# A change to a kernel

A Trainium2 kernel in Tile for eight cores. Each change is traced through the code before it is run; then its result is given, and at the end why.

## The reference

~~~python
import functools
import jax, jax.numpy as jnp
from jax import lax
import numpy as np
D_MODEL = 1024
BATCH = 1
SEQ = 256
DEPTH = 2
N_MIXERS = 2
N_SUB = 3
EPS = 1e-6
HG_KDIM = 128
HG_HEADS = D_MODEL // HG_KDIM
HG_VDIM = D_MODEL // HG_HEADS
HG_F = HG_HEADS * HG_KDIM
HG_CHUNK = 64
GM_FFN = 6 * D_MODEL
GM_HALF = GM_FFN // 2
GM_GROUPS = 8
GM_GDIM = GM_HALF // GM_GROUPS
GM_CHUNK = 128
D_FF = ((8 * D_MODEL // 3 + 127) // 128) * 128
N_HGRN = (DEPTH + 1) // 2
N_GMLP = DEPTH // 2
kernel_name = "hybrid_hgrn2_gmlp_macaron_adaln"
def rms_norm(h, g):
    hf = h.astype(jnp.float32)
    y = hf * lax.rsqrt(jnp.mean(hf * hf, axis=-1, keepdims=True) + EPS)
    return (y * g.astype(jnp.float32)).astype(h.dtype)
def layer_norm(h, g, b):
    hf = h.astype(jnp.float32)
    mu = jnp.mean(hf, axis=-1, keepdims=True)
    d = hf - mu
    y = d * lax.rsqrt(jnp.mean(d * d, axis=-1, keepdims=True) + EPS)
    return (y * g.astype(jnp.float32) + b.astype(jnp.float32)).astype(h.dtype)
def swiglu(h, w_in, w_out):
    a, b = jnp.split(h @ w_in, 2, axis=-1)
    return (jax.nn.silu(a) * b) @ w_out
def hgrn2_mix(h, w_in, w_out, out_norm, lb):
    B, S, _ = h.shape
    f32 = jnp.float32
    proj = h @ w_in
    q, f, i, g = jnp.split(proj, [HG_F, 2 * HG_F, 2 * HG_F + D_MODEL], axis=-1)
    q = jax.nn.silu(q.astype(f32))
    fx = f.astype(f32)
    log_f = jnp.logaddexp(jnp.log(lb), jnp.log1p(-lb) + jax.nn.log_sigmoid(fx))
    k = (1.0 - lb) * jax.nn.sigmoid(-fx)
    nc = S // HG_CHUNK
    def to_chunks(t, d):
        return t.reshape(B, nc, HG_CHUNK, HG_HEADS, d).transpose(1, 0, 3, 2, 4)
    qc = to_chunks(q, HG_KDIM)
    kc = to_chunks(k, HG_KDIM)
    vc = to_chunks(i.astype(f32), HG_VDIM)
    bc = jnp.cumsum(to_chunks(log_f, HG_KDIM), axis=3)
    causal = jnp.tril(jnp.ones((HG_CHUNK, HG_CHUNK), bool))[:, :, None]
    def step(state, inp):
        qb, kb, vb, bb = inp
        o_inter = jnp.einsum('bhtk,bhkv->bhtv', qb * jnp.exp(bb), state)
        diff = bb[:, :, :, None, :] - bb[:, :, None, :, :]
        decay = jnp.exp(jnp.where(causal, diff, -jnp.inf))
        scores = jnp.einsum('bhtk,bhtsk,bhsk->bhts', qb, decay, kb)
        o_intra = jnp.einsum('bhts,bhsv->bhtv', scores, vb)
        b_last = bb[:, :, -1:, :]
        k_dec = kb * jnp.exp(b_last - bb)
        new_state = state * jnp.exp(b_last[:, :, 0, :, None]) + jnp.einsum('bhsk,bhsv->bhkv', k_dec, vb)
        return new_state, o_inter + o_intra
    state0 = jnp.zeros((B, HG_HEADS, HG_KDIM, HG_VDIM), f32)
    _, o = lax.scan(step, state0, (qc, kc, vc, bc))
    o = o.transpose(1, 0, 3, 2, 4).reshape(B, S, HG_HEADS, HG_VDIM)
    gate = jax.nn.silu(g.astype(f32)).reshape(B, S, HG_HEADS, HG_VDIM)
    o = rms_norm(o, out_norm) * gate
    return o.reshape(B, S, D_MODEL).astype(h.dtype) @ w_out
def gmlp_mix(h, w_in, b_in, ln_g, ln_b, w_s, b_s, w_out):
    B, S, _ = h.shape
    z = jax.nn.gelu(h @ w_in + b_in)
    u, v = jnp.split(z, 2, axis=-1)
    v = layer_norm(v, ln_g, ln_b)
    nc = S // GM_CHUNK
    vc = v.reshape(B, nc, GM_CHUNK, GM_GROUPS, GM_GDIM)
    ws = w_s * jnp.tril(jnp.ones((GM_CHUNK, GM_CHUNK), w_s.dtype))[None]
    vm = jnp.einsum('gts,bnsgc->bntgc', ws, vc) + b_s.T[None, None, :, :, None]
    return (u * vm.reshape(B, S, GM_HALF)) @ w_out
def sublayer(x, fn, pre_g, post_g, shift, scale, gate, res_w):
    h = rms_norm(x, pre_g) * (1.0 + scale) + shift
    return x + res_w * gate * rms_norm(fn(h), post_g)
def setup_float32(seed: int = 0) -> dict:
    key = jax.random.key(0)
    ks = jax.random.split(key, 24)
    f32 = jnp.float32
    def nrm(k, shape, s):
        return s * jax.random.normal(k, shape, f32)
    return {
        "x": nrm(ks[0], (BATCH, SEQ, D_MODEL), 1.0),
        "c": nrm(ks[1], (BATCH, D_MODEL), 1.0),
        "ada_w": nrm(ks[2], (DEPTH, D_MODEL, 3 * N_SUB * D_MODEL), 0.5 * D_MODEL ** -0.5),
        "ada_b": nrm(ks[3], (DEPTH, 3 * N_SUB * D_MODEL), 0.02),
        "norm_pre": 1.0 + nrm(ks[4], (DEPTH, N_SUB, D_MODEL), 0.02),
        "norm_post": 1.0 + nrm(ks[5], (DEPTH, N_SUB, D_MODEL), 0.02),
        "ffn_w_in": nrm(ks[6], (DEPTH, 2, D_MODEL, 2 * D_FF), D_MODEL ** -0.5),
        "ffn_w_out": nrm(ks[7], (DEPTH, 2, D_FF, D_MODEL), D_FF ** -0.5),
        "hg_w_in": nrm(ks[8], (N_HGRN, D_MODEL, 2 * HG_F + 2 * D_MODEL), D_MODEL ** -0.5),
        "hg_w_out": nrm(ks[9], (N_HGRN, D_MODEL, D_MODEL), D_MODEL ** -0.5),
        "hg_out_norm": 1.0 + nrm(ks[10], (N_HGRN, HG_VDIM), 0.02),
        "hg_lb": nrm(ks[11], (DEPTH + 1, HG_F), 0.1),
        "gm_w_in": nrm(ks[12], (N_GMLP, D_MODEL, GM_FFN), D_MODEL ** -0.5),
        "gm_b_in": nrm(ks[13], (N_GMLP, GM_FFN), 0.02),
        "gm_ln_g": 1.0 + nrm(ks[14], (N_GMLP, GM_HALF), 0.02),
        "gm_ln_b": nrm(ks[15], (N_GMLP, GM_HALF), 0.02),
        "gm_w_s": nrm(ks[16], (N_GMLP, GM_GROUPS, GM_CHUNK, GM_CHUNK), GM_CHUNK ** -0.5),
        "gm_b_s": 1.0 + nrm(ks[17], (N_GMLP, GM_GROUPS, GM_CHUNK), 0.02),
        "gm_w_out": nrm(ks[18], (N_GMLP, GM_HALF, D_MODEL), GM_HALF ** -0.5),
    }
def reference_float32(x, c, ada_w, ada_b, norm_pre, norm_post, ffn_w_in, ffn_w_out,
              hg_w_in, hg_w_out, hg_out_norm, hg_lb,
              gm_w_in, gm_b_in, gm_ln_g, gm_ln_b, gm_w_s, gm_b_s, gm_w_out):
    B = x.shape[0]
    lb_all = jnp.cumsum(jax.nn.softmax(hg_lb.astype(jnp.float32), axis=0), axis=0)
    cond = jax.nn.silu(c)
    for i in range(DEPTH):
        mod = (cond @ ada_w[i] + ada_b[i]).reshape(B, 3 * N_SUB, D_MODEL)[:, :, None, :]
        j = i // N_MIXERS
        if i % N_MIXERS == 0:
            mixer = functools.partial(hgrn2_mix, w_in=hg_w_in[j], w_out=hg_w_out[j],
                                      out_norm=hg_out_norm[j], lb=lb_all[i])
        else:
            mixer = functools.partial(gmlp_mix, w_in=gm_w_in[j], b_in=gm_b_in[j], ln_g=gm_ln_g[j],
                                      ln_b=gm_ln_b[j], w_s=gm_w_s[j], b_s=gm_b_s[j], w_out=gm_w_out[j])
        fns = (functools.partial(swiglu, w_in=ffn_w_in[i, 0], w_out=ffn_w_out[i, 0]),
               mixer,
               functools.partial(swiglu, w_in=ffn_w_in[i, 1], w_out=ffn_w_out[i, 1]))
        res_ws = (0.5, 1.0, 0.5)
        for s in range(N_SUB):
            x = sublayer(x, fns[s], norm_pre[i, s], norm_post[i, s],
                         mod[:, 3 * s], mod[:, 3 * s + 1], mod[:, 3 * s + 2], res_ws[s])
    return x
_drawn_inputs = setup_float32
def setup_float32(seed=0):
    import zlib
    import numpy as np
    out = dict(_drawn_inputs(seed))
    spreads = {}
    factors = {'norm_pre': 4.254,
     'norm_post': 5.616,
     'hg_out_norm': 7.929,
     'hg_lb': 8.0,
     'gm_b_in': 8.0,
     'gm_ln_g': 8.0,
     'gm_ln_b': 8.0,
     'gm_b_s': 8.0}
    for name, (base, spread) in spreads.items():
        noise = np.random.default_rng([zlib.crc32(name.encode()), seed]).standard_normal(out[name].shape)
        drawn = base * np.exp(spread * noise) if base else spread * noise
        out[name] = __import__('jax').numpy.asarray(drawn.astype(out[name].dtype))
    for name, factor in factors.items():
        out[name] = (out[name] * factor).astype(out[name].dtype)
    return out
def setup_inputs():
    return {k: jnp.asarray(v).astype(jnp.bfloat16) for k, v in setup_float32(0).items()}
def reference(**inputs):
    out = reference_float32(**{k: v.astype(jnp.float32) for k, v in inputs.items()})
    return jax.tree.map(lambda v: v.astype(jnp.bfloat16), out)
~~~

## The kernel

This version passes the check below. Parts that the changes do not touch are left out, as marked.

~~~python
import ml_dtypes
import numpy as np
import concourse.bass as bass
from concourse import mybir
BF = mybir.dt.bfloat16
F32 = mybir.dt.float32
I32 = mybir.dt.int32
ACTF = mybir.ActivationFunctionType
OP = mybir.AluOpType
AX = mybir.AxisListType
ALL = ("core_a", "core_b", "hbm")
EPS = 1e-6
RSQRT_MAGIC = float(0x5F3759DF)
NCH = 8
FF = 352
KT = (128, 128, 96)
GC = 384
# ... lines 18 to 20 left out
def input_shard_spec():
    return {
# ... lines 23 to 27 left out
        "gm_ln_g": (None, ALL),
        "gm_ln_b": (None, ALL),
        "gm_w_s": (None, ALL, None, None),
        "gm_b_s": (None, ALL, None),
        "gm_w_out": (None, ALL, None),
    }
def _tables():
# ... lines 35 to 38 left out
    M = np.zeros((n, 8, n), np.float32)
    for l in range(7):
# ... lines 41 to 45 left out
        M[:, l] = same & right & (s < mid)
    G[:, 7] = s > t
    G[:, 8] = s <= t
    M[:, 7] = s == t
    ident = np.eye(n, dtype=np.float32)
    tri = (s <= t).astype(np.float32)
    stat = (t // 8 == s // 8) / 1024.0
    tab = np.concatenate([ident, tri, stat, G.reshape(n, -1), M.reshape(n, -1)], axis=1)
    return tab.astype(ml_dtypes.bfloat16)
def kernel(tc, ins, outs):
    nc = tc.nc
    x, out = ins["x"], outs[0]
    pid = nc.sync.partition_id()
    tab_d = nc.inline_tensor(_tables(), name="tables")
    E = mybir.EngineType
    pe, act, dve, pool, sp = nc.tensor, nc.scalar, nc.vector, nc.gpsimd, nc.sync
    with (
        tc.sbuf_pool(name="cst", bufs=1) as cp,
        tc.sbuf_pool(name="wts", bufs=1) as wp,
        tc.sbuf_pool(name="xch", bufs=1) as xp,
        tc.sbuf_pool(name="wk", bufs=2) as wk,
        tc.psum_pool(name="ps", bufs=1) as pp,
    ):
# ... lines 69 to 78 stand in the diff
        ):
            sems = list(cc.sems)
            last = [None]
            def mm(*a, **k):
                last[0] = pe.matmul(*a, **k)
            def tr(*a, **k):
                last[0] = pe.transpose(*a, **k)
            def send(dst, src, **pat):
                sem = sems.pop()
# ... lines 88 to 99 stand in the diff
                src = ins["ada_w"][i // 3, :, (i % 3) * 3072:(i % 3 + 1) * 3072]
                if eng is not None:
                    eng.dma_start(out=ada[i][:], in_=src)
# ... lines 103 to 116 stand in the diff
            adab = [cp.tile([72, 128], BF, name=f"adab{l}") for l in range(2)]
            sp.dma_start(out=adab[0][:], in_=ins["ada_b"][0].rearrange("(c d) -> c d", d=128))
            lbn = cp.tile([128, 3, 128], BF, name="lbn")
            sp.dma_start(out=lbn[:], in_=ins["hg_lb"].rearrange("(o a) b -> o a b", o=1).broadcast_to([128, 3, 128]))
            w_in = {}
            w_out = {}
            def load_ffn(i):
                l, j = i // 2, i % 2
                wi = wp.tile([128, NCH, 2, FF], BF, name=f"wi{i}", tag="wi", bufs=2)
                for k in range(NCH):
                    bulk(wi[:, k], ins["ffn_w_in"][l, j, k * 128:(k + 1) * 128, :]
                         .rearrange("p (a e) -> p a e", a=2)[:, :, bass.ds(pid * FF, FF)])
                w_in[i] = wi
                wo = wp.tile([128, 3, 1024], BF, name=f"wo{i}", tag="wo", bufs=2)
                for k in range(3):
                    for q in range(2):
# ... lines 133 to 138 stand in the diff
            sp.dma_start(out=onm[:], in_=ins["hg_out_norm"][0].rearrange("(p o) -> p o", o=1))
            hwi = wp.tile([128, NCH, 4, 128], BF, name="hwi")
            for k in range(NCH):
                bulk(hwi[:, k], ins["hg_w_in"][0, k * 128:(k + 1) * 128, :]
                     .rearrange("p (f e) -> p f e", f=4)[:, :, bass.ds(pid * 128, 128)])
            for q in range(2):
                n = 17 * 64
# ... lines 146 to 151 stand in the diff
            load_ffn(2)
            load_ada(4)
            gwi = wp.tile([128, NCH, 2, GC], BF, name="gwi")
# ... lines 155 to 172 stand in the diff
                    bulk(gwo[:, k, q * 512:(q + 1) * 512], ins["gm_w_out"][0, k * 128:(k + 1) * 128, q * 512:(q + 1) * 512])
            load_ada(5)
            load_ffn(3)
            ident = tab[:, 0:128]
            tri = tab[:, 128:256]
            Gt = tab[:, 384:384 + 9 * 128]
            Mt = tab[:, 384 + 9 * 128:384 + 17 * 128].rearrange("p (l t) -> p l t", t=128)
            onesV = cp.tile([128, 128], BF, name="onesV")
            dve.memset(onesV[:], 1.0 / 128)
            ones1 = cp.tile([128, 128], BF, name="ones1")
            dve.memset(ones1[:], 1.0)
            epsc = cp.tile([128, 1], F32, name="epsc")
            dve.memset(epsc[:], EPS)
            nhalf = cp.tile([128, 1], F32, name="nhalf")
            dve.memset(nhalf[:], -0.5)
            def act_tables(name):
                act.preload_act_table_set(name)
            SILU, LN_EXP, GELU = "silu_and_others", "natural_log_exp_and_others", "gelu_apprx_tanh_and_others"
            identf = cp.tile([128, 128], F32, name="identf")
            statf = cp.tile([128, 128], F32, name="statf")
            act_tables(LN_EXP)
            ce = cp.tile([128, 1], F32, name="ce")
            act.activation(ce[:], c_sb[:], ACTF.Exp, scale=-1.0)
            dve.tensor_scalar(ce[:], ce[:], 1.0, None, OP.add)
            dve.reciprocal(ce[:], ce[:])
            cond = cp.tile([128, 1], BF, name="cond")
            dve.tensor_tensor(cond[:], ce[:], c_sb[:], OP.mult)
            dve.tensor_copy(statf[:], tab[:, 256:384])
            dve.tensor_copy(identf[:], ident)
            def warm(dst, n):
                for _ in range(n):
                    mm(dst, ident, ident, start=True, stop=True)
            def ada_mm(i):
                ps = pp.tile([128, 24], F32, name="ps_ada", tag="st")
                for j in range(24):
                    mm(ps[:, j:j + 1], ada[i][:, j * 128:(j + 1) * 128], cond[:], start=True, stop=True)
                sb = wk.tile([128, 24], F32, name="ada_sb")
                act.copy(sb[:], ps[:])
                send(modb[i][:], sb[:], repeat="R p f -> S p R f")
            def rows_to_cols(src, rows, name):
                ps = pp.tile([128, rows], BF, name="ps_rt", tag="st")
                tr(ps[:], src, tab[0:rows, 0:rows])
                sb = cp.tile([128, rows], F32, name=name)
                dve.tensor_copy(sb[:], ps[:])
                return sb
            coefs = {}
            def mods_dve(i):
                eng = dve if i == 0 else pool
                red = wk.tile([128, 24], F32, name="mods_r")
                dve.tensor_reduce(red[:], modb[i][:].rearrange("p r j -> p j r"), AX.X, OP.add)
                m = cp.tile([128, 24], F32, name=f"mods{i}")
                eng.tensor_tensor(m[:], red[:], adabT[i // 3][:, (i % 3) * 24:(i % 3 + 1) * 24], OP.add)
                ac = wk.tile([128, 2, NCH], F32, name="ac")
                eng.tensor_scalar(m[:, 8:16], m[:, 8:16], 1.0, None, OP.add)
                eng.tensor_tensor(ac[:, 0, :], m[:, 8:16], prmT[:, i * 8:i * 8 + 8], OP.mult)
                eng.tensor_tensor(ac[:, 1, :], m[:, 16:24], prmT[:, 48 + i * 8:56 + i * 8], OP.mult)
                coefs[i] = [ac, m[:, 0:8]]
# ... lines 230 to 236 stand in the diff
                ps = pp.tile([128, 2, 128], F32, name="ps_ac", tag="st")
                for j in range(2):
                    mm(ps[:, j, :], acb[:, j].rearrange("p t c -> p (t c)"), identf[:], start=True, stop=True)
                tb = wk.tile([128, 2, 128], F32, name="act")
                act.copy(tb[:], ps[:])
                coefs[i] = (tb[:, 0, :], coefs[i][1], tb[:, 1, :])
            def bc_ch(ap):
                return ap.unsqueeze(2).broadcast_to([128, NCH, 16])
            def row_sq(src, ss):
                jk = wk.tile([128, 128], BF, name="c_sq")
                act.activation(jk[:], src, ACTF.Square, accum_out=ss)
            def tok_mean(ss, n, name):
                ps = pp.tile([128, n], F32, name="ps_st", tag="st")
                mm(ps[:], statf[:], ss, start=True, stop=True)
                return ps
            def rsqrt(v, name):
                y = wk.tile([128, 1], F32, name=name)
                pool.tensor_tensor(y[:], v, nhalf[:], OP.pow)
# ... lines 255 to 308 stand in the diff
                n = len(parts)
                def unit(kt):
                    for b in range(2):
                        for d in range(4):
                            mm(po[b][:, d, :], lhs(kt, b * 4 + d), rhs(kt), start=(kt == 0 and d == 0), stop=(kt == n - 1 and d == 3), skip_group_check=True)
                        if kt < n - 1:
                            continue
                        o_v = po[b][:].rearrange("p c (s t) -> p s t c", t=16)
                        s_v = src[:, :, :, b * 4:b * 4 + 4]
                        if b == 0:
                            dve.tensor_copy(s_v, o_v)
                        else:
                            act.copy(s_v, o_v)
                    if kt == n - 1:
                        send(a2a[s][h][:], src[:].rearrange("p s t c -> p s (t c)"), rearrange="R p S f -> S p R f")
                return [lambda kt=kt: unit(kt) for kt in range(n)]
            def ffn_units(i, s, h):
                hv = h_now[h]
                hid = [wk.tile([128, 128], BF, name=f"hid{j}") for j in range(3)]
                pab = [None] * 3
                def w_unit(j, ab):
                    n = KT[j]
                    if ab == 0:
                        pab[j] = pp.tile([128, 2, 128], F32, name="ps_ab", tag=f"ab{j}")
                    p = pab[j]
                    if j == 0 and ab == 0:
                        warm(p[:, 0, :], 30 if s == 0 and h == 0 else 8)
                    for k in range(NCH):
                        mm(p[0:n, ab, :], w_in[i][:, k, ab, j * 128:j * 128 + n], hv(k), start=(k == 0), stop=(k == NCH - 1))
                def post(j):
                    n, p = KT[j], pab[j]
                    e = wk.tile([128, 128], F32, name="f_e")
                    act.activation(e[0:n, :], p[0:n, 0, :], ACTF.Silu)
                    dve.tensor_tensor(hid[j][0:n, :], e[0:n, :], p[0:n, 1, :], OP.mult)
                o = emit_out(s, h, lambda kt, ch: w_out[i][0:KT[kt], kt, ch * 128:(ch + 1) * 128],
                             lambda kt: hid[kt][0:KT[kt], :], KT)
                u = {f"{'ab'[ab]}{j}": (lambda j=j, ab=ab: w_unit(j, ab)) for j in range(3) for ab in range(2)}
                u.update({f"p{j}": (lambda j=j: post(j)) for j in range(3)})
                u.update({f"w{j}": o[j] for j in range(3)})
                return u
            def hg_setup_b():
                e = hg_keep["e"]
                sm = cp.tile([128, 128], F32, name="lb_s")
                dve.tensor_tensor(sm[:], e[:, 0, :], e[:, 1, :], OP.add)
                dve.tensor_tensor(sm[:], sm[:], e[:, 2, :], OP.add)
                dve.reciprocal(sm[:], sm[:])
                lb = cp.tile([128, 128], F32, name="lb_n")
                dve.tensor_tensor(lb[:], e[:, 0, :], sm[:], OP.mult)
                oml = cp.tile([128, 128], F32, name="oml_n")
                dve.tensor_scalar(oml[:], lb[:], -1.0, 1.0, OP.mult, OP.add)
# ... lines 359 to 361 left out
                dve.tensor_tensor(lbl[:], oml[:], lbh[:], OP.subtract)
                hg_keep["hl"] = (lb, lbh, lbl)
            def hg_setup_c():
                lb, lbh, lbl = hg_keep["hl"]
                ps = pp.tile([128, 128], F32, name="ps_lb", tag="st")
                mm(ps[:, 0:1], lbh[:], ident[:, 0:1], start=True, stop=False)
                mm(ps[:, 0:1], lbl[:], ident[:, 0:1], start=False, stop=True)
                omt = cp.tile([128, 1], F32, name="omt")
                dve.tensor_copy(omt[:], ps[:, 0:1])
                onf = cp.tile([128, 1], F32, name="onf")
                dve.tensor_copy(onf[:], onm[:])
                hg_keep["c"] = (lb, omt, onf)
                adabT[1] = rows_to_cols(adab[1][:], 72, "adabT1")
            def hg_units(s, h):
                lb, omt, onf = hg_keep["c"]
                t = {}
                hv = h_now[h]
                def u_hc():
                    t["hc"] = wk.tile([128, NCH, 128], BF, name="h_contig")
                    contig(s - 1, h, t["hc"])
                def u_nat():
                    pfi = pp.tile([128, 2, 128], F32, name="ps_fi", tag="ab0")
                    warm(pfi[:, 0, :], 8)
                    for k in range(NCH):
                        mm(pfi[:], t["hc"][:, k, :], hwi[:, k, 1:3, :], start=(k == 0), stop=(k == NCH - 1))
                    e = wk.tile([128, 128], F32, name="hg_e", tag="b6")
                    act.activation(e[:], pfi[:, 0, :], ACTF.Exp, scale=-1.0)
                    dve.tensor_scalar(e[:], e[:], BIG, None, OP.min)
                    r = wk.tile([128, 128], F32, name="hg_r", tag="b7")
                    dve.tensor_tensor(r[:], e[:], lb[:], OP.mult)
                    ln1 = wk.tile([128, 128], F32, name="hg_ln1", tag="f_e")
                    act.activation(ln1[:], e[:], ACTF.Ln, bias=1.0)
                    act.activation(r[:], r[:], ACTF.Ln, bias=1.0)
                    t.update(r=r, ln1=ln1, pfi=pfi)
                def u_nat2():
                    r, ln1, pfi = t["r"], t["ln1"], t["pfi"]
                    ln = wk.tile([128, 128], F32, name="hg_ln")
                    dve.tensor_tensor(ln[:], r[:], ln1[:], OP.subtract)
                    hi = wk.tile([128, 128], BF, name="hg_hi")
                    dve.tensor_copy(hi[:], ln[:])
# ... lines 402 to 503 left out
                u = dict(hc=u_hc, nat=u_nat, nat2=u_nat2, v=u_v, r3=u_r3, x=u_x, gt=u_g, q=lambda: u_tr(0), g=lambda: u_tr(1), f=lambda: u_tr(2), arg=u_arg, qkg=u_qkg,
                         sc=u_sc, ho=u_ho, hn=u_hn)
                (u["out"],) = emit_out(
                    s, h, lambda kt, ch: hwo[:, ch * 128:(ch + 1) * 128], lambda kt: t["oh"][:], (128,))
                return u
            gm = {}
            def gm_setup(i):
                if i == 0:
                    gm["bu"] = rows_to_cols(gbu[:], 3, "gm_bu")
                    ps = pp.tile([128, 128], BF, name="ps_wsT", tag="st")
                    tr(ps[:], gws[:], ident)
                    wsT = cp.tile([128, 128], BF, name="wsT")
                    dve.tensor_tensor(wsT[:], tri, ps[:], OP.mult)
                    gm["wsT"] = wsT
                    return
                ps2 = pp.tile([1, 128], F32, name="ps_wsum", tag="st")
                mm(ps2[:], ones1[:, 0:1], gm["wsT"][:], start=True, stop=True)
# ... lines 521 to 525 left out
                dve.tensor_tensor(wsl[:], wsr[:], wsh[:], OP.subtract)
                gm["rows"] = (wsh, wsl)
            def gm_units(s, h):
                t = {}
                hv = h_now[h]
                def u_hc():
                    t["hc"] = wk.tile([128, NCH, 128], BF, name="h_contig")
                    contig(s - 1, h, t["hc"])
                def u_v():
                    pv = pp.tile([128, GC], F32, name="ps_v", tag="ab0")
                    warm(pv[:, 0:128], 10)
                    for k in range(NCH):
                        mm(pv[:], t["hc"][:, k, :], gwi[:, k, 1, :], start=(k == 0), stop=False)
                    mm(pv[:], ones1[0:1, :], gbv[:], start=False, stop=True)
                    t["pv"] = pv
                def u_vg():
                    pv = t["pv"]
                    vg = wk.tile([128, GC], BF, name="gm_vg", tag="b0")
                    act.activation(vg[:], pv[:], ACTF.Gelu_apprx_tanh)
                    st = wk.tile([128, 6], F32, name="gm_bn")
                    dve.bn_stats(st[:], vg[:])
# ... lines 547 to 549 left out
                    dve.memset(tp[:, 0:1], float(GC))
                    dve.tensor_copy(tp[:, 1:2], mv[:, 0:1])
                    dve.tensor_scalar(tp[:, 2:3], mv[:, 1:2], float(GC), None, OP.mult)
                    send(lnst[h][:], tp[:], repeat="R p f -> S p R f")
                    t["vg"] = vg
                def u_u(j):
                    if j == 0:
                        t["pu"] = pp.tile([128, 3, 128], F32, name="ps_u", tag="ab1")
                        t["uT"] = wk.tile([128, 3, 128], BF, name="gm_uT", tag="b3")
                    pu, uT = t["pu"], t["uT"]
                    for k in range(NCH):
                        mm(pu[:, j, :], gwi[:, k, 0, j * 128:(j + 1) * 128], hv(k), start=(k == 0), stop=(k == NCH - 1))
                def u_ug():
                    for j in range(3):
                        act.activation(t["uT"][:, j, :], t["pu"][:, j, :], ACTF.Gelu_apprx_tanh, bias=gm["bu"][:, j:j + 1])
                def u_b():
                    wsh, wsl = gm["rows"]
                    t["psp"] = pp.tile([128, 3, 128], F32, name="ps_sp", tag="ab2")
                    for j in range(3):
                        gl = glb[:, j * 128:(j + 1) * 128]
                        mm(t["psp"][:, j, :], gl, wsh[:], start=(j == 0), stop=False, skip_group_check=True)
                        mm(t["psp"][:, j, :], gl, wsl[:], start=False, stop=False, skip_group_check=True)
                        mm(t["psp"][:, j, :], ones1[0:1, :], gbs[:], start=False, stop=False, skip_group_check=True)
                def u_ln():
                    mv = wk.tile([128, 2], F32, name="gm_mv2")
                    dve.bn_aggr(mv[:], lnst[h][:].rearrange("p r f -> p (r f)"))
                    dve.tensor_scalar(mv[:, 1:2], mv[:, 1:2], EPS, None, OP.add)
                    rs = rsqrt(mv[:, 1:2], "gmr")[:]
                    vh = wk.tile([128, GC], BF, name="gm_vh", tag="b5")
                    dve.scalar_tensor_tensor(vh[:], t["vg"][:], mv[:, 0:1], glg[:], OP.subtract, OP.mult)
                    wr = wk.tile([128, 128], BF, name="gm_wr")
                    dve.tensor_scalar(wr[:], gm["wsT"][:], rs, None, OP.mult)
                    t.update(vh=vh, wr=wr)
                def u_sp():
                    hid = wk.tile([128, 3, 128], BF, name="gm_hid", tag="b6")
                    for j in range(3):
                        mm(t["psp"][:, j, :], t["vh"][:, j * 128:(j + 1) * 128], t["wr"][:], start=False, stop=True, skip_group_check=True)
                        dve.tensor_tensor(hid[:, j, :], t["uT"][:, j, :], t["psp"][:, j, :], OP.mult)
                    t["hid"] = hid
                u = dict(hc=u_hc, v=u_v, vg=u_vg, ug=u_ug, u0=lambda: u_u(0), u1=lambda: u_u(1), u2=lambda: u_u(2), b=u_b, ln=u_ln, sp=u_sp)
                o = emit_out(s, h, lambda kt, ch: gwo[:, kt, ch * 128:(ch + 1) * 128], lambda kt: t["hid"][:, kt, :], (128,) * 3)
                u.update(o0=o[0], o1=o[1], o2=o[2])
                return u
            xb = [cp.tile([128, 128], BF, name=f"xb{h}") for h in range(2)]
            def chain_segs(s, h):
                t = {}
                C = coefs[s][2]
                v_old, v_new = vsq[h][s % 2], vsq[h][(s + 1) % 2]
                def c_y():
                    py = pp.tile([128, 128], F32, name="ps_y", tag=f"y{h}")
                    for r in range(8):
# ... lines 601 to 636 stand in the diff
                    dve.tensor_tensor(xa[:], xres[h][:], coefs[s + 1][0], OP.mult)
# ... lines 638 to 644 stand in the diff
                    mm(pt[:], t["hs"][:], ident, start=True, stop=True)
# ... lines 646 to 700 stand in the diff
~~~

## The check

Each version is built for the chip and then run in the instruction-level simulator with its race detector on. The run must end, and the outputs must be finite and agree with the reference within bounds. A version can fail by a data race, a semaphore race, a deadlock, NaN or inf, wrong values, a read of memory that it has not written, or a refusal by the build. The simulator fills memory that was never written with NaN and refuses most reads of bytes that still belong to an earlier tile. Tile gives a tile its slot at its first write; tiles of one tag take their slots in the order in which the code first writes them, while other ready work may be reordered; a deadlock over slots is found when the kernel is built.

## Change 1, to the kernel above

~~~diff
--- before.py
+++ after.py
@@ -69,10 +69,9 @@
         a2a = [[xp.tile([128, 8, 128], BF, name=f"a2a{s}{h}") for h in range(2)] for s in range(6)]
         agb = [[xp.tile([128, 8, NCH, 16], BF, name=f"ag{s}{h}") for h in range(2)] for s in range(6)]
         modb = [xp.tile([128, 8, 24], F32, name=f"mod{i}") for i in range(6)]
-        ag0 = [xp.tile([128, 8, NCH, 16], BF, name=f"agx{h}") for h in range(2)]
         lnst = [xp.tile([128, 8, 3], F32, name=f"lnst{h}") for h in range(2)]
         shared = [t[:] for p in a2a for t in p] + [t[:] for p in agb for t in p]
-        shared += [t[:] for t in modb + ag0 + lnst]
+        shared += [t[:] for t in modb + lnst]
         with (
             tc.collective(replica_groups=[list(range(8))], shared_outs=shared, sems=34) as cc,
             tc.manual_schedule(engines={E.PE, E.Activation, E.DVE, E.Pool, E.SP}),
@@ -88,12 +87,23 @@
                 inc = cc.remote_dma_broadcast_einops(dst, src, remote_sem=sem, **pat)
                 cc.wait_inc(sem, inc, acquire=[dst])
             flow = []
+            queue = []
             def bulk(dst, src):
+                if lazy[0]:
+                    queue.append((dst, src))
+                    return
                 d = sp.dma_start(out=dst, in_=src)
                 if len(flow) >= WINDOW and len(flow) > FREE:
                     tc.add_manual_dep(d.ins, flow[-WINDOW].ins.name, mybir.DependencyInfo(
                         mybir.DependencyClass.Sync, mybir.DependencyReason.DATA), reason="load window")
                 flow.append(d)
+            lazy = [False]
+            def pump(n):
+                for dst, src in queue[:n]:
+                    d = sp.dma_start(out=dst, in_=src)
+                    tc.add_manual_dep(d.ins, last[0].ins.name, mybir.DependencyInfo(
+                        mybir.DependencyClass.Sync, mybir.DependencyReason.DATA), reason="load pace")
+                del queue[:n]
             ada = {}
             def load_ada(i, eng=None):
                 ada[i] = wp.tile([128, 3072], BF, name=f"ada{i}", tag="ada", bufs=3)
@@ -103,14 +113,14 @@
                 else:
                     for k in range(4):
                         bulk(ada[i][:, k * 768:(k + 1) * 768], src[:, k * 768:(k + 1) * 768])
-            load_ada(0, act)
             c_sb = cp.tile([128, 1], BF, name="c_sb")
             sp.dma_start(out=c_sb[:], in_=ins["c"][0].rearrange("(p o) -> p o", o=1))
             tab = cp.tile([128, 384 + 17 * 128], BF, name="tab")
             sp.dma_start(out=tab[:, 0:384], in_=tab_d[:, 0:384])
-            xo = cp.tile([128, 2, 128], BF, name="xo")
-            for h in range(2):
-                sp.dma_start(out=xo[:, h, :], in_=x[0, bass.ds(pid * 16 + h * 128, 16), :].rearrange("t (c d) -> (t c) d", d=128))
+            xa0 = [wk.tile([128, 1024], BF, name="xall", tag="a2a_src") for h in range(2)]
+            sp.dma_start(out=xa0[0][:], in_=x[0, 0:128, :])
+            load_ada(0, sp)
+            sp.dma_start(out=xa0[1][:], in_=x[0, 128:256, :])
             prm = cp.tile([96, 128], BF, name="prm")
             sp.dma_start(out=prm[0:48, :], in_=ins["norm_pre"].rearrange("l s (c d) -> (l s c) d", d=128))
             sp.dma_start(out=prm[48:96, :], in_=ins["norm_post"].rearrange("l s (c d) -> (l s c) d", d=128))
@@ -133,6 +143,9 @@
                         bulk(wo[0:KT[k], k, q * 512:(q + 1) * 512], ins["ffn_w_out"][l, j, k * 128:k * 128 + KT[k], q * 512:(q + 1) * 512])
                 w_out[i] = wo
             load_ffn(0)
+            xo = cp.tile([128, 2, 128], BF, name="xo")
+            for h in range(2):
+                sp.dma_start(out=xo[:, h, :], in_=x[0, bass.ds(pid * 16 + h * 128, 16), :].rearrange("t (c d) -> (t c) d", d=128))
             load_ada(1)
             sp.dma_start(out=adab[1][:], in_=ins["ada_b"][1].rearrange("(c d) -> c d", d=128))
             onm = cp.tile([128, 1], BF, name="onm")
@@ -146,6 +159,19 @@
                 bulk(tab[:, 384 + q * n:384 + (q + 1) * n], tab_d[:, 384 + q * n:384 + (q + 1) * n])
             hwo = wp.tile([128, 1024], BF, name="hwo")
             bulk(hwo[:], ins["hg_w_out"][0])
+            gbu = cp.tile([3, 128], BF, name="gbu")
+            bulk(gbu[:], ins["gm_b_in"][0, bass.ds(pid * GC, GC)].rearrange("(a b) -> a b", b=128))
+            gbv = cp.tile([1, GC], BF, name="gbv")
+            bulk(gbv[:], ins["gm_b_in"][:, bass.ds(pid * GC + 8 * GC, GC)])
+            glg = cp.tile([128, GC], BF, name="glg")
+            bulk(glg[:], ins["gm_ln_g"].broadcast_to([128, GC]))
+            glb = cp.tile([1, GC], BF, name="glb")
+            bulk(glb[:], ins["gm_ln_b"][:, :])
+            gws = cp.tile([128, 128], BF, name="gws")
+            bulk(gws[:], ins["gm_w_s"][0, 0])
+            gbs = cp.tile([1, 128], BF, name="gbs")
+            bulk(gbs[:], ins["gm_b_s"][0])
+            lazy[0] = True
             load_ada(2)
             load_ffn(1)
             load_ada(3)
@@ -155,18 +181,6 @@
             for k in range(NCH):
                 bulk(gwi[:, k], ins["gm_w_in"][0, k * 128:(k + 1) * 128, :]
                      .rearrange("p (a e) -> p a e", a=2)[:, :, bass.ds(pid * GC, GC)])
-            gbu = cp.tile([3, 128], BF, name="gbu")
-            sp.dma_start(out=gbu[:], in_=ins["gm_b_in"][0, bass.ds(pid * GC, GC)].rearrange("(a b) -> a b", b=128))
-            gbv = cp.tile([1, GC], BF, name="gbv")
-            sp.dma_start(out=gbv[:], in_=ins["gm_b_in"][:, bass.ds(pid * GC + 8 * GC, GC)])
-            glg = cp.tile([128, GC], BF, name="glg")
-            sp.dma_start(out=glg[:], in_=ins["gm_ln_g"].broadcast_to([128, GC]))
-            glb = cp.tile([1, GC], BF, name="glb")
-            sp.dma_start(out=glb[:], in_=ins["gm_ln_b"][:, :])
-            gws = cp.tile([128, 128], BF, name="gws")
-            sp.dma_start(out=gws[:], in_=ins["gm_w_s"][0, 0])
-            gbs = cp.tile([1, 128], BF, name="gbs")
-            sp.dma_start(out=gbs[:], in_=ins["gm_b_s"][0])
             gwo = wp.tile([128, 3, 1024], BF, name="gwo")
             for k in range(3):
                 for q in range(2):
@@ -230,7 +244,7 @@
             def mods_bc(i):
                 ac = coefs[i][0]
                 acb = wk.tile([128, 2, 16, NCH], F32, name="acb", tag="acb", bufs=1)
-                pool.tensor_copy(acb[:], ac[:].unsqueeze(2).broadcast_to([128, 2, 16, NCH]))
+                act.copy(acb[:], ac[:].unsqueeze(2).broadcast_to([128, 2, 16, NCH]))
                 coefs[i].append(acb)
             def mods_pe(i):
                 acb = coefs[i][2]
@@ -255,54 +269,63 @@
                 return y
             h_now = {}
             def publish(s, h, hb):
-                buf = agb[s][h] if s >= 0 else ag0[h]
+                buf = agb[s][h]
                 send(buf[:], hb, repeat="R p c t -> S p R c t")
                 h_now[h] = lambda ch: buf[:, :, ch, :]
             def contig(s, h, hc):
                 dve.tensor_copy(hc[:].rearrange("p c (r t) -> p r c t", t=16), agb[s][h][:])
             adabT = [None, None]
             xres = [cp.tile([128, 128], F32, name=f"xres{h}") for h in range(2)]
+            vsq = [[cp.tile([128, 1], F32, name=f"vsq{h}{q}") for q in range(2)] for h in range(2)]
+            hg_keep = {}
+            lb_max = cp.tile([128, 128], F32, name="lb_mx")
+            lb_e = cp.tile([128, 3, 128], F32, name="lb_e")
+            hg_keep["e"] = lb_e
+            def x_norm(h):
+                ss = wk.tile([128, 1], F32, name="x_ss")
+                jk = wk.tile([128, 1024], BF, name="x_sq", tag="b4")
+                act.activation(jk[:], xa0[h][:], ACTF.Square, accum_out=ss[:])
+                v = wk.tile([128, 1], F32, name="x_v")
+                dve.tensor_scalar(v[:], ss[:], 1.0 / 1024, EPS, OP.mult, OP.add)
+                r = rsqrt(v[:], "x_r")
+                xs = wk.tile([128, 1024], BF, name="x_s", tag="b1")
+                dve.tensor_scalar(xs[:], xa0[h][:], r[:], None, OP.mult)
+                pts = [pp.tile([128, 4, 128], F32, name="ps_x", tag=("y0", "y1", "o0", "o1")[h * 2 + b]) for b in range(2)]
+                for c in range(NCH):
+                    mm(pts[c // 4][:, c % 4, :], xs[:, c * 128:(c + 1) * 128], ident, start=True, stop=True)
+                return pts
+            pts = [x_norm(0)]
             ada_mm(0)
-            ss0 = [wk.tile([128, 1], F32, name="c_s0") for h in range(2)]
-            for h in range(2):
-                row_sq(xo[:, h, :], ss0[h][:])
-            vsq = [[cp.tile([128, 1], F32, name=f"vsq{h}{q}") for q in range(2)] for h in range(2)]
+            pts.append(x_norm(1))
             prmT = rows_to_cols(prm[:], 96, "prmT")
             adabT[0] = rows_to_cols(adab[0][:], 72, "adabT0")
-            r0 = []
-            for h in range(2):
-                ps = tok_mean(ss0[h][:], 1, "r0")
-                dve.tensor_scalar(vsq[h][0][:], ps[:], EPS, None, OP.add)
-                r0.append(rsqrt(vsq[h][0][:], "r0"))
-            xr, pt0 = [], []
-            for h in range(2):
-                xr.append(wk.tile([128, 128], BF, name="c_hs"))
-                act.activation(xr[h][:], xo[:, h, :], ACTF.Copy, scale=r0[h][:])
-                pt0.append(pp.tile([128, 128], F32, name="ps_pt", tag=f"y{h}"))
-                mm(pt0[h][:], xr[h][:], ident, start=True, stop=True)
-            hg_keep = {}
-            lb_max = cp.tile([128, 128], F32, name="lb_mx")
-            dve.tensor_tensor(lb_max[:], lbn[:, 0, :], lbn[:, 1, :], OP.max)
-            dve.tensor_tensor(lb_max[:], lb_max[:], lbn[:, 2, :], OP.max)
-            lb_e = cp.tile([128, 3, 128], F32, name="lb_e")
-            dve.tensor_tensor(lb_e[:], lbn[:], lb_max[:].unsqueeze(1).broadcast_to([128, 3, 128]), OP.subtract)
-            act.activation(lb_e[:], lb_e[:], ACTF.Exp)
-            hg_keep["e"] = lb_e
-            act_tables(SILU)
             half = prmT[:, 48:96].rearrange("p (l s c) -> p l s c", l=2, s=3)
             for j in (0, 2):
                 dve.tensor_scalar(half[:, :, j, :], half[:, :, j, :], 0.5, None, OP.mult)
+            dve.tensor_tensor(lb_max[:], lbn[:, 0, :], lbn[:, 1, :], OP.max)
+            dve.tensor_tensor(lb_max[:], lb_max[:], lbn[:, 2, :], OP.max)
+            dve.tensor_tensor(lb_e[:], lbn[:], lb_max[:].unsqueeze(1).broadcast_to([128, 3, 128]), OP.subtract)
+            act.activation(lb_e[:], lb_e[:], ACTF.Exp)
+            act_tables(SILU)
             mods_dve(0)
             for h in range(2):
-                pt = pt0[h][:].rearrange("p (t c) -> p c t", t=16)
-                ha = wk.tile([128, NCH, 16], F32, name="c_xa")
-                dve.tensor_tensor(ha[:], pt, bc_ch(coefs[0][0][:, 0, :]), OP.mult)
-                hb = wk.tile([128, NCH, 16], BF, name="c_hb")
-                dve.tensor_tensor(hb[:], ha[:], bc_ch(coefs[0][1]), OP.add)
-                publish(-1, h, hb[:])
+                hb = wk.tile([128, NCH, 128], BF, name="h_first", tag="h_contig")
+                ca, cb = coefs[0][0][:, 0, :], coefs[0][1]
+                for c in range(NCH):
+                    src = pts[h][c // 4][:, c % 4, :]
+                    if c % 2 == 0:
+                        dve.tensor_scalar(hb[:, c, :], src, ca[:, c:c + 1], cb[:, c:c + 1], OP.mult, OP.add)
+                    else:
+                        act.activation(hb[:, c, :], src, ACTF.Identity, scale=ca[:, c:c + 1], bias=cb[:, c:c + 1])
+                h_now[h] = lambda ch, hb=hb: hb[:, ch, :]
             mods_bc(0)
-            for h in range(2):
-                dve.tensor_copy(xres[h][:], xo[:, h, :])
+            def own_rows():
+                for h in range(2):
+                    dve.tensor_copy(xres[h][:], xo[:, h, :])
+                    ss = wk.tile([128, 1], F32, name="c_s0")
+                    row_sq(xo[:, h, :], ss[:])
+                    ps = tok_mean(ss[:], 1, "r0")
+                    dve.tensor_scalar(vsq[h][0][:], ps[:], EPS, None, OP.add)
             def emit_out(s, h, lhs, rhs, parts):
                 po = [pp.tile([128, 4, 128], F32, name="ps_o", tag=f"o{b}") for b in range(2)]
                 src = wk.tile([128, 8, 16, NCH], BF, name="a2a_src")
@@ -601,36 +624,35 @@
                         mm(py[:], a2a[s][h][:, r, :], ident, start=(r == 0), stop=(r == 7))
                     ss = wk.tile([128, 3], F32, name="c_ss")
                     row_sq(py[:], ss[:, 0:1])
-                    t.update(ss=ss, py=py)
-                def c_d():
-                    ss = t["ss"]
                     yc = wk.tile([128, 128], F32, name="c_yc")
-                    dve.tensor_tensor(yc[:], C, t["py"][:], OP.mult)
+                    dve.tensor_tensor(yc[:], C, py[:], OP.mult)
+                    t.update(ss=ss, yc=yc)
+                def c_s():
+                    ss, yc = t["ss"], t["yc"]
+                    ps = tok_mean(ss[:, 0:1], 1, "rp")
+                    v = wk.tile([128, 1], F32, name="rpv")
+                    dve.tensor_scalar(v[:], ps[:], EPS, None, OP.add)
+                    t["r"] = rsqrt(v[:], "rp")
                     if s < 5:
                         jk = wk.tile([128, 128], F32, name="c_jk")
                         dve.tensor_tensor_reduce(jk[:], xres[h][:], yc[:], 2.0, 0.0, OP.mult, OP.add, ss[:, 1:2])
                         row_sq(yc[:], ss[:, 2:3])
-                    t["yc"] = yc
-                def c_s():
-                    ps = tok_mean(t["ss"][:, 0:1], 1, "rp")
-                    v = wk.tile([128, 1], F32, name="rpv")
-                    dve.tensor_scalar(v[:], ps[:], EPS, None, OP.add)
-                    t["r"] = rsqrt(v[:], "rp")
+                        q = wk.tile([128, 1], F32, name="c_q")
+                        dve.reciprocal(q[:], v[:])
+                        t["q"] = q
                 def c_m():
-                    ps = tok_mean(t["ss"][:, 1:3], 2, "rq")
-                    t["m"] = wk.tile([128, 2], F32, name="c_m")
-                    dve.tensor_copy(t["m"][:], ps[:])
-                def c_w():
                     r = t["r"][:]
                     if s == 5:
                         xb = wk.tile([128, 128], BF, name="c_xb")
                         dve.scalar_tensor_tensor(xb[:], t["yc"][:], r, xres[h][:], OP.mult, OP.add)
                         send(agb[s][h][:].rearrange("p r c t -> p r (c t)"), xb[:], repeat="R p f -> S p R f")
                         return
-                    m = t["m"]
+                    ps = tok_mean(t["ss"][:, 1:3], 2, "rq")
+                    m = wk.tile([128, 2], F32, name="c_m")
+                    dve.tensor_copy(m[:], ps[:])
                     w = wk.tile([128, 1], F32, name="c_w")
-                    dve.scalar_tensor_tensor(w[:], m[:, 1:2], r, m[:, 0:1], OP.mult, OP.add)
-                    dve.scalar_tensor_tensor(v_new[:], w[:], r, v_old[:], OP.mult, OP.add)
+                    dve.scalar_tensor_tensor(w[:], m[:, 1:2], t["q"][:], v_old[:], OP.mult, OP.add)
+                    dve.scalar_tensor_tensor(v_new[:], m[:, 0:1], r, w[:], OP.mult, OP.add)
                     t["rq"] = rsqrt(v_new[:], "rq")
                     dve.scalar_tensor_tensor(xres[h][:], t["yc"][:], r, xres[h][:], OP.mult, OP.add)
                     xa = wk.tile([128, 128], F32, name="c_xa")
@@ -638,7 +660,7 @@
                     t["xa"] = xa
                 def c_h():
                     hs = wk.tile([128, 128], BF, name="c_hs")
-                    act.activation(hs[:], t["xa"][:], ACTF.Copy, scale=t["rq"][:])
+                    dve.tensor_scalar(hs[:], t["xa"][:], t["rq"][:], None, OP.mult)
                     t["hs"] = hs
                 def c_t():
                     pt = pp.tile([128, 128], F32, name="ps_pt", tag=f"y{h}")
@@ -646,55 +668,56 @@
                     hb = wk.tile([128, NCH, 16], BF, name="c_hb")
                     dve.tensor_tensor(hb[:], pt[:].rearrange("p (t c) -> p c t", t=16), bc_ch(coefs[s + 1][1]), OP.add)
                     publish(s, h, hb[:])
-                return dict(Y=c_y, D=c_d, S=c_s, M=c_m, W=c_w, H=c_h, T=c_t)
+                return dict(Y=c_y, S=c_s, M=c_m, H=c_h, T=c_t)
             def final(h):
                 src = agb[5][h][:].rearrange("p r c t -> p r (c t)")
                 dst = out[0, h * 128:(h + 1) * 128, :].rearrange("(r t) (c d) -> (t c) r d", t=16, d=128)
                 sp.dma_start(out=dst, in_=src)
-            FFN_ORDER = "a0 b0 p0 Y a1 S D b1 M W p1 a2 b2 p2 H w0 T w1 w2"
             def run(order, *dicts, **fns):
                 table = {}
                 for d in dicts:
                     table.update(d)
                 table.update(fns)
                 for n in order.split():
-                    if n in table:
+                    if n.isdigit():
+                        pump(int(n))
+                    elif n in table:
                         table[n]()
             def pre(p, d):
                 return {p + k: v for k, v in d.items()}
             def mods_fns(i):
-                return dict(AD=lambda: ada_mm(i), MD=lambda: (mods_dve(i), mods_bc(i)), MP=lambda: mods_pe(i))
-            def pumps():
-                return {}
+                return dict(AD=lambda: ada_mm(i), MD=lambda: mods_dve(i), MB=lambda: mods_bc(i), MP=lambda: mods_pe(i))
             def ffn(i, s, c, orders, **fns):
                 for h in range(2):
-                    run(orders[h], ffn_units(i, s, h), c, pumps(), fns)
+                    run(orders[h], ffn_units(i, s, h), c, fns)
                     c = chain_segs(s, h)
                 return c
-            PLAIN = ("a0 b0 p0 Y a1 S D b1 M W p1 a2 b2 p2 H w0 T w1 w2 AD",
-                     "MD a0 b0 p0 Y a1 S D b1 MP M W p1 a2 b2 p2 H w0 T w1 w2")
-            c = ffn(0, 0, {}, ("a0 b0 p0 a1 b1 MP0 p1 a2 b2 p2 AD w0 w1 w2 LB", "MD a0 b0 p0 Y a1 S D LC b1 MP M W p1 a2 b2 p2 H w0 T w1 w2"),
-                    MP0=lambda: mods_pe(0), LB=hg_setup_b, LC=hg_setup_c, **mods_fns(1))
+            PLAIN = ("a0 b0 p0 AD Y 3 a1 S b1 M p1 3 a2 b2 H p2 w0 T w1 w2 MD MB",
+                     "MP a0 b0 p0 Y 3 a1 S b1 M p1 3 a2 b2 H p2 w0 T w1 w2")
+            c = ffn(0, 0, {}, ("a0 b0 p0 MP0 a1 b1 p1 OR a2 b2 p2 AD w0 w1 w2 MD MB LB",
+                               "a0 b0 p0 Y a1 S b1 LC MP M p1 a2 b2 H p2 w0 T w1 w2"),
+                    MP0=lambda: mods_pe(0), OR=own_rows, LB=hg_setup_b, LC=hg_setup_c, **mods_fns(1))
             act_tables(LN_EXP)
             u = hg_units(1, 0)
-            run("q hc nat Y g f nat2 v S D r3 arg M W qkg H x T sc gt", u, c)
+            run("q hc nat Y g 2 f 3 nat2 v S r3 arg 4 M qkg H x 3 T sc gt 4", u, c)
             w = hg_units(1, 1)
-            run("2q 2hc 1ho 2nat 2g 1hn 2f 2nat2 2v 1out 2r3 AD 2arg 2qkg 2x MD", pre("1", u), pre("2", w), mods_fns(2))
+            run("2q 2hc 1ho 2nat 3 2g 1hn 2f 4 2nat2 2v 1out 2r3 AD 2arg 4 2qkg 2x MD MB", pre("1", u), pre("2", w), mods_fns(2))
             c = chain_segs(1, 0)
-            run("Y D 2sc MP S 2gt M W 2ho H 2hn T 2out", pre("2", w), c, mods_fns(2))
+            run("Y 4 2sc MP S 2gt M 4 2ho H 2hn T 2out 2", pre("2", w), c, mods_fns(2))
             act_tables(SILU)
             c = chain_segs(1, 1)
             c = ffn(1, 2, c, PLAIN, **mods_fns(3))
             c = ffn(2, 3, c, (PLAIN[0] + " G0", "G1 " + PLAIN[1]), G0=lambda: gm_setup(0), G1=lambda: gm_setup(1), **mods_fns(4))
             act_tables(GELU)
             u = gm_units(4, 0)
-            run("u0 hc v Y vg u1 S D u2 M W ug b H ln T", u, c)
+            run("u0 hc v Y vg u1 S 3 u2 M ug b H ln 3 T", u, c)
             w = gm_units(4, 1)
-            run("2u0 1sp 2hc 2v 1o0 1o1 2vg 1o2 AD 2u1 2u2 2b 2ug MD 2ln", pre("1", u), pre("2", w), mods_fns(5))
+            run("2u0 1sp 2hc 2v 1o0 1o1 2vg 1o2 AD 4 2u1 2u2 2b 2ug MD MB 4 2ln", pre("1", u), pre("2", w), mods_fns(5))
             c = chain_segs(4, 0)
-            run("Y S D MP M 2sp W 2o0 H 2o1 T 2o2", pre("2", w), c, mods_fns(5))
+            run("Y S MP M 2sp 2o0 H 2o1 T 2o2", pre("2", w), c, mods_fns(5))
             act_tables(SILU)
             c = chain_segs(4, 1)
-            c = ffn(3, 5, c, ("a0 b0 p0 Y a1 S D b1 M W p1 a2 b2 p2 H w0 T w1 w2", "a0 b0 p0 Y a1 S D b1 p1 W a2 b2 p2 w0 w1 w2"))
-            run("Y F S D W", c, dict(F=lambda: final(0)))
+            pump(99)
+            c = ffn(3, 5, c, ("a0 b0 p0 Y a1 S b1 M p1 a2 b2 H p2 w0 T w1 w2", "a0 b0 p0 Y a1 S b1 p1 M a2 b2 p2 w0 w1 w2"))
+            run("Y F S M", c, dict(F=lambda: final(0)))
             final(1)
~~~

### Trace

1. The diff, in order.
 - `ag0` leaves `shared`; `sems=34` stays.
 - `bulk` gains a lazy queue. `pump(n)` issues queued loads with a dependency on `last[0]`.
 - The first loads are reordered. Full x rows go to `xa0` (tag `a2a_src`), ada0 moves to SP, and `xo` loads later.
 - The small gm loads move earlier, and `lazy[0] = True` follows them.
 - `mods_bc` copies on ACT.
 - The start becomes `x_norm` (tags b4, b1, PSUM y0, y1, o0, o1), `hb` (tag h_contig) and `own_rows`.
 - The chain merges D into Y and S, and W into M, with a new `q`. `c_h` moves to DVE.
 - The order strings are rewritten, with numbers as pumps and MD split from MB.

2. Semaphores. Does a send run out, or share one? Each `send` pops one. There are 6 from `ada_mm`, 12 from `a2a`, 10 from `publish` for s 0 to 4, 2 for s = 5 and 2 for `lnst`, or 32. The old start added 2, giving 34. Two are now never popped, so nothing waits on them, and no send shares a semaphore.

3. Is every queued load issued before its reader? Queue entries, cumulative: ada2 to 4, ffn1 (8+6) to 18, ada3 to 22, ffn2 to 36, ada4 to 40, gwi to 48, gwo to 54, ada5 to 58, ffn3 to 72.
 - First hg run: 2+3+4+3+4 = 16. The second run pumps 3+4 before `AD`, so ada2 (4) is in; its total is 27.
 - Third hg run: 4+4+2 gives 37. ffn(1,2) needs 18 and has 37. Its `AD` needs ada3 at 22.
 - ffn(1,2) pumps 12, giving 49. ffn(2,3) needs 36, and its `AD` needs 40.
 - ffn(2,3) gives 61. gm needs gwo at 54, and ada5 at 58 is in before its `AD`.
 - gm pumps 6 and then 8, giving 72 by slicing. `pump(99)` finds an empty list, and ffn3 is complete before ffn(3,5).
 Every reader follows its writer in the code.

4. Can a pumped load deadlock on a slot? `wi` has 2 slots. wi2 (entries 23 to 30) replaces wi0, last read in ffn(0,0), which is emitted before any pump. wi3 starts at entry 59, in ffn(2,3), after ffn(1,2) has read wi1. `ada` has 3 slots: ada3 takes ada0's, ada4 takes ada1's (read by ffn0's AD), and ada5 takes ada2's (read in hg). First writes keep tag order. The dependency on `last[0]` names a matmul already emitted, so each edge points backward, and SP in order cannot close a cycle. `last[0]` is set by the start's matmuls long before the first pump.

5. `x_norm`. Who fills `xa0`? Both SP DMAs, under that name, before `act.activation(jk[:], xa0[h][:], ACTF.Square, ...)`. The two tiles take the two `a2a_src` slots, 2048 bytes each, the same as `src` in `emit_out`. They are last read by the DVE scaling, before any `emit_out` write. The sum runs over all 1024 features of a token, so scaling by 1/1024 with EPS is the mean with no matmul. `rsqrt` on Pool touches only SBUF.

6. PSUM at the start. Each `pts` tile is 4*128*4 = 2048 bytes, one bank. h=0 has y0 and y1, h=1 has o0 and o1. Does the second `start=True` in one bank lose the first result? The Trainium skill's PSUM page says that first_mm clears bits and not data, and each group here is a single matmul on its own columns, so all four survive. Later tiles `ps_o` and `ps_y` are first written after the `hb` loops that read `pts`. DVE (even c) and ACT (odd c) read the same bank. Both read one tile, and the tracker serializes any same-bank pair of two engines within a tensor.

7. Is `hb` right? `xs[:, c*128:...]` as stationary against `ident` gives features on partitions and tokens on columns. `ca[:, c:c+1]` and `cb[:, c:c+1]` are per-feature scale and shift, fp32 pointers on both engines, with the same product and sum as the old `bc_ch` form. `Identity` runs after the SILU preload; the ScalarE page lists identity as filler in every set. The token order h*128 + r*16 + t matches the old gathered order. Two `h_first` tiles fill the two h_contig slots, read by ffn(0,0) before the hg `h_contig` writes.

8. `own_rows`. `xres` and `vsq[h][0]` are first read by chain (0,0), in the h=1 run; `OR` sits in the h=0 run. `xo` is loaded by SP after `load_ffn(0)`. That suspicion closes.

9. Coefficients. `C = coefs[s][2]` is taken when `chain_segs` is called: for s=0 after MP0, so a row of `tb`. `coefs[s+1][0]` is read in `M`: ffn0 has `MP M`, hg `MP S 2gt M`, PLAIN[1] starts with MP, and gm has `MP M`. `tb` has 2 slots. tb2 replaces tb0, last read by chain (0,1)'s Y and by nothing after. tb3 is written in ffn(1,2) h=1, after chain (1,1)'s Y used tb1 in h=0. tb4 and tb5 follow likewise. `acb` has one slot, and MP i precedes MB i+1 each time: MP0 before MB in ffn0, then MP1 in h=1 before the hg MB.

10. Chain arithmetic. Old: v_new = (m1*r + m0)*r + v_old. New: w = m1*q + v_old, with q = 1/v = r*r, then m0*r + w. These are equal. The reduction in `c_s` reads `xres` before `c_m` updates it. `q` is made only for s<5, and s=5 returns before reading it. `ss[:,1:3]` is written in S and read in M, and all orders have S before M. In the last pass `M` sends and there is no T.

11. `act.copy` on `acb` reads SBUF fp32 with three free dims and one broadcast, and makes a plain copy. MD waits on peers' `AD` sends, which each core emits first, so no cross-core cycle appears.

12. Space. `ag0` frees 4 KiB. Tags b1 and b4 may grow to 2 KiB per slot, at most 8 KiB, and their other users are left out. Weights total about 87 KiB and exchange about 53 KiB, which leaves wide room.

13. Forecast. The riskiest new access is a pumped weight tile against its reader. The counts in step 3 close it, with ada2 tightest in order and ffn3 finished in gm. No fault was found; the remaining doubt is in left-out lines and in the builder's view of two unused semaphores.

Verdict before the run: it passes the check (chance of passing: 82 in 100).

### Result

The version passed the check.

## Why change 1 passed

A near version produced NaN or inf:

~~~text
concourse.bass_interp.WorkerFailure: Worker process crashed during simulation: 1 (exit code 1), 3 (exit code 1), 6 (exit code 1), 7 (exit code 1), 8 (exit code 1)
Worker 1 raised bass_rust.NonfiniteError: ps_rt_1765 has 384 nan elements, 100%
(The other workers' errors are in this exception's `raised`, and on stderr.)
~~~

From that version to this one:

~~~diff
--- before.py
+++ after.py
@@ -160,14 +160,4 @@
             hwo = wp.tile([128, 1024], BF, name="hwo")
             bulk(hwo[:], ins["hg_w_out"][0])
-            lazy[0] = True
-            load_ada(2)
-            load_ffn(1)
-            load_ada(3)
-            load_ffn(2)
-            load_ada(4)
-            gwi = wp.tile([128, NCH, 2, GC], BF, name="gwi")
-            for k in range(NCH):
-                bulk(gwi[:, k], ins["gm_w_in"][0, k * 128:(k + 1) * 128, :]
-                     .rearrange("p (a e) -> p a e", a=2)[:, :, bass.ds(pid * GC, GC)])
             gbu = cp.tile([3, 128], BF, name="gbu")
             bulk(gbu[:], ins["gm_b_in"][0, bass.ds(pid * GC, GC)].rearrange("(a b) -> a b", b=128))
@@ -182,4 +172,14 @@
             gbs = cp.tile([1, 128], BF, name="gbs")
             bulk(gbs[:], ins["gm_b_s"][0])
+            lazy[0] = True
+            load_ada(2)
+            load_ffn(1)
+            load_ada(3)
+            load_ffn(2)
+            load_ada(4)
+            gwi = wp.tile([128, NCH, 2, GC], BF, name="gwi")
+            for k in range(NCH):
+                bulk(gwi[:, k], ins["gm_w_in"][0, k * 128:(k + 1) * 128, :]
+                     .rearrange("p (a e) -> p a e", a=2)[:, :, bass.ds(pid * GC, GC)])
             gwo = wp.tile([128, 3, 1024], BF, name="gwo")
             for k in range(3):
@@ -700,9 +700,9 @@
             act_tables(LN_EXP)
             u = hg_units(1, 0)
-            run("q hc nat Y g f 3 nat2 v S r3 arg 3 M qkg H x 3 T sc gt 3", u, c)
+            run("q hc nat Y g 2 f 3 nat2 v S r3 arg 4 M qkg H x 3 T sc gt 4", u, c)
             w = hg_units(1, 1)
-            run("2q 2hc 1ho 2nat 3 2g 1hn 2f 3 2nat2 2v 1out 2r3 AD 2arg 3 2qkg 2x MD MB", pre("1", u), pre("2", w), mods_fns(2))
+            run("2q 2hc 1ho 2nat 3 2g 1hn 2f 4 2nat2 2v 1out 2r3 AD 2arg 4 2qkg 2x MD MB", pre("1", u), pre("2", w), mods_fns(2))
             c = chain_segs(1, 0)
-            run("Y 3 2sc MP S 2gt M 3 2ho H 2hn T 2out 3", pre("2", w), c, mods_fns(2))
+            run("Y 4 2sc MP S 2gt M 4 2ho H 2hn T 2out 2", pre("2", w), c, mods_fns(2))
             act_tables(SILU)
             c = chain_segs(1, 1)
~~~

The easiest break is a lazily queued load emitted after the code that reads it. Tile orders a read only after writes already emitted (language rule), so such a read comes before its load has written the bytes; for `gbu` here it got NaN.

`gm_setup(0)`, run as `G0` at the end of `PLAIN[0]` in `ffn(2, 3, ...)`, calls `rows_to_cols(gbu[:], 3, "gm_bu")` and then transposes `gws`. In the near version `lazy[0] = True` stood before those loads. The queue then ran ada2 to 4, ffn1 18, ada3 22, ffn2 36, ada4 40, gwi 48, gbu 49, gws 53, gbs 54. Its pumps gave 12 + 9 + 9 = 30 in the hg runs, 12 in `ffn(1, 2)` and 6 before `G0`: 48. So `gbu` was never loaded before it was read.

The message fits: `ps_rt` with 3 columns has 128 × 3 = 384 elements, 100% NaN. The other two `rows_to_cols` widths, 96 and 72, do not match.

In this version the six small loads precede `lazy[0] = True` and are issued at once. The hg pumps also rise to 16 + 11 + 10 = 37, so 55 are out by `G0`. By count either edit alone would cover `gbu` (not run).

On a chip. No chip run of this version is shown, and a pass in the simulator leaves that open.

The trace in hindsight. The forecast was right. Step 3 decided it: its queue and pump totals recount exactly. Yet it never tested `gbu` or `gws` against `G0`, a reader the near version broke; step 1 only noted that the small loads come before `lazy[0] = True`.

Step 12, "Weights total about 87 KiB", is false: the printed weight tiles make 81920 bytes, 80 KiB. Step 13, "ada2 tightest in order", is false: 23 entries are pumped before its `AD` against 4 needed, 19 spare, while ada5 has 67 against 58, 9 spare.

Step 12 also rested on left-out users of b1 and b4. The pass settles that doubt about space, and the two unused semaphores of 34.

To carry over. When loads are deferred into a queue drained at counted points, number the entries and the drains up to every reader, small setup reads such as `gm_setup(0)` included, not only the large weights.
